# A change to a kernel

A Trainium2 kernel in Tile. Each change is traced through the code before it is run; then its result is given, and at the end why.

## The inputs

From the reference program:

~~~python
D_MODEL = 1024
BATCH = 1
SEQ = 256
DEPTH = 2
N_MIXERS = 2
N_A = (DEPTH + 1) // 2
N_B = DEPTH // 2
EPS = 1e-6
A_HEADS = 4
A_DQK = D_MODEL // 8
A_DV = D_MODEL // 4
A_CHUNK = 64
A_TOK = 2 * A_HEADS * A_DQK + 2 * A_HEADS * A_DV + 2 * A_HEADS
B_HEADS = 16
B_KV_HEADS = 2
B_GROUP = B_HEADS // B_KV_HEADS
B_HD = D_MODEL // 16
B_WINDOW = 128
B_BLOCK = 128
B_TOK = (B_HEADS + 2 * B_KV_HEADS) * B_HD
ROT_DIM = B_HD // 4
ROPE_THETA = 500000.0
N_MEM = 256
M_HEADS = 4
M_HD = D_MODEL // 8
M_Q = M_HEADS * M_HD
A_IN = A_TOK + M_Q
B_IN = B_TOK + M_Q
A_OUT = A_HEADS * A_DV + M_Q
B_OUT = B_HEADS * B_HD + M_Q
D_FF = 256 * ((8 * D_MODEL // 3 + 255) // 256)
kernel_name = 'hybrid_mlstm_swa_sink_memxattn_macaron'
_drawn_inputs = setup_inputs
def setup_inputs(seed: int = 0) -> dict:
    key = jax.random.key(seed)
    ks = jax.random.split(key, 32)
    f32 = jnp.float32
    def normal(k, shape, scale):
        return jax.random.normal(k, shape, f32) * scale
    def gain(k, shape):
        return 1.0 + 0.05 * jax.random.normal(k, shape, f32)
    x = normal(ks[0], (BATCH, SEQ, D_MODEL), 1.0)
    mem = normal(ks[1], (BATCH, N_MEM, D_MODEL), 1.0)
    start = jax.random.randint(ks[2], (BATCH, 1), 0, 4096, dtype=jnp.int32)
    positions = start + jnp.arange(SEQ, dtype=jnp.int32)[None, :]
    i_bias = normal(ks[3], (N_A, A_HEADS), 0.1)
    f_bias = jnp.linspace(3.0, 6.0, A_HEADS, dtype=f32)[None, :] + normal(ks[4], (N_A, A_HEADS), 0.1)
    return {
        'x': x,
        'mem': mem,
        'positions': positions,
        'mem_norm_g': gain(ks[5], (D_MODEL,)),
        'mem_w_kv': normal(ks[6], (D_MODEL, 2 * M_Q), D_MODEL ** -0.5),
        'ffn1_norm_g': gain(ks[7], (DEPTH, D_MODEL)),
        'ffn1_w_in': normal(ks[8], (DEPTH, D_MODEL, 2 * D_FF), D_MODEL ** -0.5),
        'ffn1_w_out': normal(ks[9], (DEPTH, D_FF, D_MODEL), 0.5 * D_FF ** -0.5),
        'mix_norm_g': gain(ks[10], (DEPTH, D_MODEL)),
        'ffn2_norm_g': gain(ks[11], (DEPTH, D_MODEL)),
        'ffn2_w_in': normal(ks[12], (DEPTH, D_MODEL, 2 * D_FF), D_MODEL ** -0.5),
        'ffn2_w_out': normal(ks[13], (DEPTH, D_FF, D_MODEL), 0.5 * D_FF ** -0.5),
        'xa_q_norm_g': gain(ks[14], (DEPTH, M_HD)),
        'xa_k_norm_g': gain(ks[15], (DEPTH, M_HD)),
        'a_w_in': normal(ks[16], (N_A, D_MODEL, A_IN), D_MODEL ** -0.5),
        'a_gate_b': jnp.concatenate([i_bias, f_bias], axis=-1),
        'a_h_norm_g': gain(ks[17], (N_A, A_HEADS * A_DV)),
        'a_w_out': normal(ks[18], (N_A, A_OUT, D_MODEL), 0.5 * A_OUT ** -0.5),
        'b_w_in': normal(ks[19], (N_B, D_MODEL, B_IN), D_MODEL ** -0.5),
        'b_q_norm_g': gain(ks[20], (N_B, B_HD)),
        'b_k_norm_g': gain(ks[21], (N_B, B_HD)),
        'b_sinks': normal(ks[22], (N_B, B_HEADS), 0.5),
        'b_w_out': normal(ks[23], (N_B, B_OUT, D_MODEL), 0.5 * B_OUT ** -0.5),
    }
def setup_inputs(seed=0):
    import zlib
    import numpy as np
    out = dict(_drawn_inputs(seed))
    spreads = {}
    factors = {'mem_norm_g': 8.0,
     'ffn1_norm_g': 3.611,
     'ffn2_norm_g': 4.008,
     'xa_q_norm_g': 8.0,
     'xa_k_norm_g': 8.0,
     'a_h_norm_g': 5.228,
     'b_q_norm_g': 23.267,
     'b_k_norm_g': 26.895,
     'b_sinks': 64.0}
    for name, (base, spread) in spreads.items():
        noise = np.random.default_rng([zlib.crc32(name.encode()), seed]).standard_normal(out[name].shape)
        drawn = base * np.exp(spread * noise) if base else spread * noise
        out[name] = __import__('jax').numpy.asarray(drawn.astype(out[name].dtype))
    for name, factor in factors.items():
        out[name] = (out[name] * factor).astype(out[name].dtype)
    return out
~~~

## The kernel

This version passes the check below. Parts that the changes do not touch are left out, as marked.

~~~python
import math
from contextlib import ExitStack
import numpy as np
import concourse.bass as bass
import concourse.tile as tile
from concourse import mybir
from concourse._compat import with_exitstack
F32 = mybir.dt.float32
F32R = mybir.dt.float32r
BF16 = mybir.dt.bfloat16
I32 = mybir.dt.int32
AF = mybir.ActivationFunctionType
ALU = mybir.AluOpType
AX = mybir.AxisListType
PSUM = bass.MemoryType.PSUM
P = 128
T = 256
D = 1024
FF = 2816
EPS = 1e-6
NEG = -1e30
ROT = 16
THETA = 500000.0
C_ID, C_FREQ, C_MASK, C_END = 0, 128, 136, 392
def constants():
    c = np.zeros((P, C_END), np.float32)
    i = np.arange(P)
    c[:, C_ID:C_ID + P] = np.eye(P)
    freq = (np.float32(THETA) ** (-np.arange(0, ROT, 2, dtype=np.float32) / np.float32(ROT))).astype(np.float32)
    c[:, C_FREQ:C_FREQ + 8] = freq
    q, k = i[:, None], i[None, :]
    c[:, C_MASK:C_MASK + P] = np.where(q <= k, 0.0, NEG)
    m = np.zeros((P, 3 * P), np.float32)
    m[:, :P] = np.where(k <= q, 0.0, NEG)
    m[:, P:2 * P] = np.where(k > q, 0.0, NEG)
    m[:, 2 * P:3 * P] = m[:, :P]
    return c, m
G_MEM, G_F1, G_MIX, G_F2, G_XQ, G_XK, G_AH, G_BQ, G_BK, G_END = 0, 8, 24, 40, 56, 58, 60, 68, 69, 70
LAT = dict(pieces=1, norm=7.5, norm_b=4.8, mnorm=2.4, x0=16.0, x0_b=7.5, mkeys=7.2, cross=9.5, cross_s=1.5,
           cross_m=3.7, cross_p=8.7, cross_o=3.0, gates=20.0, scores=2.2, scores_m=8.4, num=6.9, num_r=7.5,
           keys=5.5, keys_d=7.2, query=9.0, head=1.5, head_m=2.5, head_p=9.3, head_o=4.0)
WARM = 18
class Weave:
    def __init__(self):
        self.now, self.live, self.seq = 0.0, [], 0
    def spawn(self, chain, delay=0.0):
        self.live.append([self.now + delay, self.seq, chain])
        self.seq += 1
    def step(self, c):
        self.now = max(self.now, c[0])
        try:
            c[0] = self.now + next(c[2])
        except StopIteration:
            self.live.remove(c)
    def ready(self):
        c = [c for c in self.live if c[0] <= self.now]
        return min(c, key=lambda c: c[1]) if c else None
    def run(self, main):
        for need in main:
            while need is not None and not need():
                self.step(min(self.live, key=lambda c: (c[0], c[1])))
            c = self.ready()
            while c is not None:
                self.step(c)
                c = self.ready()
        while self.live:
            self.step(min(self.live, key=lambda c: (c[0], c[1])))
@with_exitstack
def tile_trunk(ctx: ExitStack, tc: tile.TileContext, a, out):
    nc = tc.nc
    seq = [0]
    def mk(pool, shape, dt, tag):
        seq[0] += 1
        return pool.tile(shape, dt, tag=tag, name=f"{tag}_{seq[0]}")
    def pool(name, bufs, **kw):
        return ctx.enter_context(tc.tile_pool(name=name, bufs=bufs, **kw))
    cst = pool("cst", 1)
    wv = Weave()
    xhp = pool("xhp", 4)
    xlp = pool("xlp", 4)
    up = pool("up", 31)
    vp = pool("vp", 2)
    wrp = pool("wrp", 5)
    whp = pool("whp", 8)
    wlp = pool("wlp", 8)
    tp = pool("tp", 7)
    sp = pool("sp", 2)
    ap1 = pool("ap1", 1)
    gp = pool("gp", 1)
    cp = pool("cp", 24)
    pb8 = pool("pb8", 8, space=PSUM)
    tt = nc.vector.tensor_tensor
    tabled = [None]
    def act(*args, **kw):
        ins = nc.scalar.activation(*args, **kw)
        if args[2] not in (AF.Copy, AF.Square):
            tabled[0] = ins
    def table(name):
        with tc.issue_after(tabled[0].ins):
            nc.scalar.preload_act_table_set(name)
    def unit(dt):
        return mk(up, [P, 2, T], dt, "u")
    def tmp():
        return mk(tp, [P, 2, T], F32, "t")
    def col():
        return mk(cp, [P, 16], F32, "col")
    def mo():
        return mk(pb8, [P, 512], F32, "bank")
    def halves(ps):
        return ps.rearrange("p (h t) -> p h t", h=2)
# ... lines 111 to 132 left out
    gqk = mk(cst, [P, 2], F32, "gqk")
    def late_constants():
        nc.gpsimd.dma_start(mask.rearrange("p a b -> p (a b)")[:, :3 * P], a["mask"])
        nc.gpsimd.dma_start(gbias, a["a_gate_b"][0].rearrange("(s h) -> h s", h=4))
        nc.gpsimd.dma_start(sink, a["b_sinks"][0].partition_broadcast(P))
        nc.gpsimd.dma_start(posi, a["positions"][0].rearrange("(h p) -> p h", p=P))
        nc.vector.tensor_copy(identb, ident)
        nc.vector.tensor_copy(maskb, mask.rearrange("p a b -> p (a b)")[:, :3 * P])
        for i, (n, r) in enumerate((("b_q_norm_g", G_BQ), ("b_k_norm_g", G_BK))):
            nc.gpsimd.dma_start(gblk[:, i], a[n][0, :ROT].partition_broadcast(P))
            nc.vector.tensor_copy(gcut[:, i:i + 1], g(r))
        for e in range(2):
            nc.vector.memset(gcut[e * 64:e * 64 + ROT], 1.0)
        nc.vector.tensor_scalar(nsink, sink, -1.0, None, op0=ALU.mult)
        tt(out=gqk, in0=gcol[:, G_XQ:G_XQ + 2], in1=gcol[:, G_XK:G_XK + 2], op=ALU.mult)
        return
        yield
    def g(i):
        return gcol[:, i:i + 1]
    pieces = [1]
    last = [None]
    def split(src, shape):
        hi = mk(whp, shape, F32R, "wh")
        lo = mk(wlp, shape, F32R, "wl")
        n = shape[1] // pieces[0]
        for i in range(pieces[0]):
            last[0] = nc.scalar.copy(hi[:, i * n:(i + 1) * n], src[:, i * n:(i + 1) * n])
            tt(out=lo[:, i * n:(i + 1) * n], in0=src[:, i * n:(i + 1) * n],
               in1=hi[:, i * n:(i + 1) * n].bitcast(F32), op=ALU.subtract)
        return hi, lo
    def wtile(src, nk, ncol=256):
        raw = mk(wrp, [P, nk, ncol], F32, "wr")
        nc.sync.dma_start(raw, src)
        return split(raw, [P, nk, ncol])
    def wcols(w, c0, kh):
        return wtile(w.rearrange("(k p) f -> p k f", p=P)[:, kh * 4:(kh + 1) * 4, c0:c0 + 256], 4)
    def mm3(ps, wh, wl, xh, xl, start, stop):
        nc.tensor.matmul(ps, wh, xh, start=start, stop=False, skip_group_check=True)
        nc.tensor.matmul(ps, wh, xl, start=False, stop=False, skip_group_check=True)
        nc.tensor.matmul(ps, wl, xh, start=False, stop=stop, skip_group_check=True)
        wv.now += 0.328
    def mmf(ps, lhsT, rhs, n, start=True, stop=True):
        nc.tensor.matmul(ps, lhsT, rhs, start=start, stop=stop, skip_group_check=True)
        wv.now += max(0.213, n * 0.00182)
    def transpose(ps, src):
        k = src.shape[0]
        nc.tensor.transpose(ps, src, ident[:k, :k])
        wv.now += 0.107
    def split_gain(src, gc, hi, lo):
        act(hi, src, AF.Copy, scale=gc)
        nc.vector.scalar_tensor_tensor(out=lo, in0=src, scalar=gc, in1=hi.bitcast(F32),
                                       op0=ALU.mult, op1=ALU.subtract)
    def split_plain(src, hi, lo):
        nc.scalar.copy(hi, src)
        tt(out=lo, in0=src, in1=hi.bitcast(F32), op=ALU.subtract)
    def rsqrt_cols(dst, src, n, scale):
        c = col()
        nc.vector.tensor_scalar(c[:, :n], src, scale, EPS, op0=ALU.mult, op1=ALU.add)
        nc.gpsimd.tensor_tensor(out=dst, in0=c[:, :n], in1=mhalf[:, :n], op=ALU.pow)
    def bcast_rows(ps, cols):
        for h in range(2):
            mmf(ps[:, h * P:(h + 1) * P], cols[:, h:h + 1].to_broadcast([P, P]), ident, P)
    def pair(x):
        return x.unsqueeze(1).to_broadcast([P, 2, T])
    class Norm:
        def __init__(self, gi, rows=True, half=True):
            self.gi, self.rows, self.half, self.rc = gi, rows, half, None
            self.done = False
            self.xT, self.xh, self.xl = [], [], []
        def put(self, xn):
            c2 = len(self.xT)
            hi, lo = mk(xhp, [P, 2, T], F32R, "xh"), mk(xlp, [P, 2, T], F32R, "xl")
            for m in range(2):
                split_gain(xn[:, m], g(self.gi + 2 * c2 + m), hi[:, m], lo[:, m])
            self.xh.append(hi)
            self.xl.append(lo)
            self.xT.append(xn)
            self.square(xn, c2 == 0)
            if c2 == 3:
                self.fold()
        def square(self, xn, first):
            if first:
                self.acc = mk(ap1, [P, 2, T], F32, "acc")
                act(self.acc, xn, AF.Square)
            else:
                sq = tmp()
                act(sq, xn, AF.Square)
                tt(out=self.acc, in0=self.acc, in1=sq, op=ALU.add)
        def fold(self):
            tt(out=self.acc[:, 0], in0=self.acc[:, 0], in1=self.acc[:, 1], op=ALU.add)
        def chain(self, gap=LAT['norm_b']):
            pc = mo()
            for h in range(2):
                mmf(pc[:, h:h + 1], self.acc[:, 0, h * P:(h + 1) * P], ones, 1)
            self.rc = mk(sp, [P, 2], F32, "rc")
            rsqrt_cols(self.rc, pc[:, 0:2], 2, 1.0 / D)
            if not self.rows:
                self.done = True
                return
            yield gap
            ps = mo()
            bcast_rows(ps, self.rc)
            self.rb = mk(sp, [P, T], F32, "rb")
            nc.scalar.copy(self.rb, ps[:, :T])
            if self.half:
                self.hrb = mk(sp, [P, T], F32, "hrb")
                act(self.hrb, ps[:, :T], AF.Copy, scale=0.5)
            self.done = True
        def ready(self):
            return self.done
    class Group:
        def __init__(self, w, c0, xh, xl, rows=False):
            self.ps, self.rows, self.xh, self.xl = halves(mo()), rows, xh, xl
            self.w, self.c0 = w, c0
        def first_part(self, wt):
            n = 4 // len(wt)
            for i, m, k in ((i, m, k) for q in range(len(wt)) for i in range(3) for m in range(2)
                            for k in range(q * n, q * n + n)):
                w = [t[:, k % (4 // len(wt)), m * P:(m + 1) * P] for t in wt[k * len(wt) // 4]]
                x = (self.xh, self.xl)[i == 1][k // 2][:, k % 2]
                s, mv = (w[i == 2], x) if not self.rows else (None, None)
                if self.rows:
                    ms = slice(m * P, (m + 1) * P)
                    s, mv = x[:, ms], wt[k * len(wt) // 4][i == 2][:, k % (4 // len(wt))]
                nc.tensor.matmul(self.ps[:, m], s, mv, start=i == 0 and m == 0 and k == 0, stop=False,
                                 skip_group_check=True)
                wv.now += 0.109
            yield
        def part(self, kh, wt=None):
            wt = wt or wcols(self.w, self.c0, kh)
            wt = wt if isinstance(wt, list) else [wt]
            for m in range(2):
                ms = slice(m * P, (m + 1) * P)
                for k in range(4):
                    kc = kh * 4 + k
                    h, l = self.xh[kc // 2][:, kc % 2], self.xl[kc // 2][:, kc % 2]
                    wh, wl = (w[:, k % (4 // len(wt))] for w in wt[k * len(wt) // 4])
                    if self.rows:
                        mm3(self.ps[:, m], h[:, ms], l[:, ms], wh, wl,
                            start=kc == 0 and m == 0, stop=kc == 7)
                    else:
                        mm3(self.ps[:, m], wh[:, ms], wl[:, ms], h, l,
                            start=kc == 0 and m == 0, stop=kc == 7)
                yield
        def all(self):
            for kh in range(2):
                yield from self.part(kh)
    def head_scales(rc, hd, scaled):
        c = mk(sp, [P, 4], F32, "qsc")
        nc.vector.scalar_tensor_tensor(out=c[:, 0:2], in0=rc, scalar=1.0 / hd, in1=rc, op0=ALU.mult, op1=ALU.mult)
        nc.vector.tensor_scalar_mul(c[:, 2:4], rc, hd ** -0.5 if scaled else 1.0)
        return c
    def head_norm(dst, src, n, hsc):
# ... lines 286 to 298 left out
        tt(out=dst.rearrange("p h (m d) -> p h m d", m=n), in0=src.rearrange("p h (m d) -> p h m d", m=n),
           in1=v[:, 8:8 + 2 * n].rearrange("p (h m) -> p h m", h=2).unsqueeze(3).to_broadcast([P, 2, n, hd]),
           op=ALU.mult)
    def turn(rows):
        ps = mo()
        for m in range(2):
            for h in range(2):
                transpose(ps[:, m * T + h * P:m * T + (h + 1) * P], rows[:, h, m * P:(m + 1) * P])
        return halves(ps)
    kT = [mk(cst, [P, 2, T], F32, f"kT{i}") for i in range(2)]
    vM = mk(cst, [P, 2, 512], F32, "vM")
    x0 = Norm(G_F1)
    def memory():
        idle = tmp().rearrange("p a b -> p (a b)")[:, :T].bitcast(BF16)
        nc.vector.memset(idle, 0.0)
        bank = mo()
        for i in range(WARM):
            nc.tensor.matmul(bank, idle[:, :P], idle, start=True, stop=True, skip_group_check=True)
        wkv = a["mem_w_kv"]
        mh, ml, wfirst = [], [], []
        for c2 in range(4):
            nc.sync.dma_start(memT[c2], a["memT"][:, 2 * c2:2 * c2 + 2])
            hi, lo = unit(F32R), unit(F32R)
            for m in range(2):
                split_gain(memT[c2][:, m], g(G_MEM + 2 * c2 + m), hi[:, m], lo[:, m])
            mh.append(hi)
            ml.append(lo)
            if c2 == 0:
                v = wkv.rearrange("(k p) f -> p k f", p=P)
                wfirst.append([wtile(v[:, k:k + 2, 0:256], 2) for k in (0, 2)])
            if c2 == 2:
                wfirst.append(wcols(wkv, 0, 1))
        norm = Norm(G_MEM, rows=False)
        def keys(gi, kr):
            nc.scalar.copy(kT[gi], turn(kr))
            return
            yield
        for gi in range(2):
            gr = Group(wkv, gi * 256, mh, ml, rows=True)
            for kh in range(2):
                if gi == 0 and kh == 0:
                    yield from gr.first_part(wfirst[0])
                else:
                    yield from gr.part(kh, wfirst[kh] if gi == 0 else None)
            if gi == 0:
                first = gr
                continue
            nc.sync.dma_start(con, a["con"])
            with tc.issue_after(last[0].ins):
                for c2 in range(4):
                    norm.square(memT[c2], c2 == 0)
            norm.fold()
            wv.spawn(norm.chain(), LAT['mnorm'])
            gv = Group(wkv, 512, mh, ml, rows=True)
            yield from gv.all()
            for c2 in range(4):
                nc.sync.dma_start(xT[c2], a["xT"][:, 2 * c2:2 * c2 + 2])
            yield norm.ready
            hsc = head_scales(norm.rc, P, False)
            for i, q in enumerate((first, gr)):
                kr = tmp()
                head_norm(kr, q.ps, 2, hsc)
                wv.spawn(keys(i, kr), LAT['mkeys'] + 1.5 * i)
        for gi in range(2):
            if gi == 0:
                gr = gv
            else:
                gr = Group(wkv, 768, mh, ml, rows=True)
                yield from gr.all()
            for h in range(2):
                act(vM[:, h, gi * 256:(gi + 1) * 256], gr.ps[:, h], AF.Copy, scale=norm.rc[:, h:h + 1])
            if gi == 0:
                with tc.issue_after(last[0].ins):
                    for c2 in range(4):
                        x0.put(xT[c2])
                wv.spawn(x0.chain(LAT['x0_b']), LAT['x0'])
    KG = [(0, 4), (4, 4), (8, 4), (12, 4), (16, 4), (20, 2)]
    def ffn_in(x, w_in, hh, hl, mid=None):
        def hidden(ps):
            t = tmp()
            for m in range(2):
                tt(out=t[:, m], in0=ps[m][:, :T], in1=x.rb, op=ALU.mult)
            act(t, t, AF.Silu)
            for m in range(2):
                tt(out=t[:, m], in0=t[:, m], in1=ps[m][:, T:], op=ALU.mult)
            hi, lo = unit(F32R), unit(F32R)
            split_plain(t, hi, lo)
            hh.append(hi)
            hl.append(lo)
        waiting = []
        for gi in range(11):
            ps = [mo(), mo()]
            for kh in range(2):
                for part in range(2):
                    wh, wl = wcols(w_in, part * FF + gi * 256, kh)
                    for m in range(2):
                        for k in range(4):
                            kc = kh * 4 + k
                            mm3(ps[m][:, part * T:(part + 1) * T],
                                wh[:, k, m * P:(m + 1) * P], wl[:, k, m * P:(m + 1) * P],
                                x.xh[kc // 2][:, kc % 2], x.xl[kc // 2][:, kc % 2],
                                start=kc == 0 and part == 0, stop=kc == 7)
                        yield
            waiting.append(ps)
            if gi == 0 and not x.done:
                continue
            yield x.ready
            for ps in waiting:
                hidden(ps)
            waiting.clear()
            if mid is not None and gi == 5:
                wv.spawn(mid())
    def ffn(x, w_in, w_out, nxt=None, mid=None):
        pieces[0] = 1
        hh, hl = [], []
        yield from ffn_in(x, w_in, hh, hl, mid)
        w = w_out.rearrange("(k p) f -> p k f", p=P)
        def products(ps, m, kg, wt, start):
            ms = slice(m * P, (m + 1) * P)
            for k in range(kg[1]):
                kc = kg[0] + k
                mm3(ps, wt[0][:, k, ms], wt[1][:, k, ms], hh[kc // 2][:, kc % 2], hl[kc // 2][:, kc % 2],
                    start=kc == 0 and start, stop=kc == 21)
        for c2 in range(4):
            wts = [(kg, w[:, kg[0]:kg[0] + kg[1], c2 * 256:(c2 + 1) * 256]) for kg in KG]
            if nxt is None and c2 == 3:
                wts = [(kg, wtile(src, kg[1])) for kg, src in wts]
                y = tmp()
                for m in range(2):
                    ps = mo()[:, :T]
                    for kg, wt in wts:
                        products(ps, m, kg, wt, True)
                        yield
                    tt(out=y[:, m], in0=ps, in1=x.hrb, op=ALU.mult)
                    tt(out=y[:, m], in0=y[:, m], in1=x.xT[c2][:, m], op=ALU.add)
                    nc.scalar.dma_start(out[:, 2 * c2 + m], y[:, m])
                return
            ps = mo()
            for kg, src in wts:
                wt = wtile(src, kg[1])
                for m in range(2):
                    products(ps[:, m * T:(m + 1) * T], m, kg, wt, m == 0)
                    yield
            t = tmp()
            tt(out=t, in0=halves(ps), in1=pair(x.hrb), op=ALU.mult)
            xn = unit(F32)
            tt(out=xn, in0=t, in1=x.xT[c2], op=ALU.add)
            if nxt is None:
                nc.scalar.dma_start(out[:, 2 * c2:2 * c2 + 2], xn)
            else:
                nxt.put(xn)
        wv.spawn(nxt.chain(), LAT['norm'])
    class Heads:
        def __init__(self):
            self.h, self.l, self.done = [None] * 6, [None] * 6, set()
        def tiles(self, i):
            if self.h[i] is None:
                self.h[i], self.l[i] = unit(F32R), unit(F32R)
            return self.h[i], self.l[i]
        def has(self, *kcs):
            return lambda: all(kc in self.done for kc in kcs)
    def cross_spawn(gr, gi, layer, hsc, ys):
        qn = unit(F32)
        head_norm(qn, gr.ps, 2, hsc)
        cell = []
        def queries():
            ps = turn(qn)
            qT = unit(F32)
            act(qT, ps, AF.Copy, scale=gqk[:, layer:layer + 1])
            cell.append(qT)
            for m in range(2):
                wv.spawn(head(m), LAT['cross_s'] + LAT['cross_m'] * m)
            return
            yield
        def head(m):
            hd, qT = gi * 2 + m, cell[0]
            hi, lo = ys.tiles(4 + gi)
            s = mo()
            for h in range(2):
                mmf(s[:, h * T:(h + 1) * T], qT[:, m, h * P:(h + 1) * P], kT[gi][:, m], T)
            sv = halves(s)
            c = col()
            nc.vector.tensor_reduce(out=c[:, 2:4], in_=sv, axis=AX.X, op=ALU.max, negate=True)
            p = unit(F32)
            for h in range(2):
# ... lines 484 to 495 left out
            for mc in range(2):
                mmf(o[:, :T], vM[:, mc, hd * P:(hd + 1) * P], pT[:, mc], T, mc == 0, mc == 1)
            split_plain(o[:, :T], hi[:, m], lo[:, m])
            ys.done.add(8 + hd)
        wv.spawn(queries(), LAT['cross'])
    def out_proj(x, w, order, late, ys, nxt):
        pss = [mo() for _ in range(4)]
        def wrow(kc):
            wh, wl = wtile(w[kc * P:(kc + 1) * P, :].rearrange("p (a b) -> p a b", a=4), 4)
            return wh.rearrange("p a b -> p (a b)"), wl.rearrange("p a b -> p (a b)")
        def one(kc, wt, m, start, stop):
            ms = slice(m * P, (m + 1) * P)
            mm3(pss[m // 2][:, (m % 2) * T:(m % 2 + 1) * T], wt[0][:, ms], wt[1][:, ms],
                ys.h[kc // 2][:, kc % 2], ys.l[kc // 2][:, kc % 2], start=start and m % 2 == 0, stop=stop)
        for i, kc in enumerate(order):
            yield ys.has(kc)
            wt = wrow(kc)
            for m in range(8):
                one(kc, wt, m, i == 0, False)
                if m == 3:
                    yield
            yield
        yield ys.has(*late)
        table("silu_and_others")
        wts = [wrow(kc) for kc in late]
        for c2 in range(4):
            for m in (2 * c2, 2 * c2 + 1):
                for i, kc in enumerate(late):
                    one(kc, wts[i], m, False, i == len(late) - 1)
            xn = unit(F32)
            tt(out=xn, in0=halves(pss[c2]), in1=x.xT[c2], op=ALU.add)
            nxt.put(xn)
            yield
        wv.spawn(nxt.chain(), 7.5)
    def mixer_a(x, nxt):
        w = a["a_w_in"][0]
# ... lines 532 to 535 left out
        def og_out(gr):
            t = unit(F32)
            tt(out=t, in0=gr.ps, in1=pair(x.rb), op=ALU.mult)
            act(t, t, AF.Sigmoid)
            og.append(t)
        g0, g1 = (Group(w, 2048 + i * 256, x.xh, x.xl) for i in range(2))
        for kh in range(2):
            for gr in (g0, g1):
                yield from gr.part(kh)
        g2 = Group(w, 2560, x.xh, x.xl)
        yield from g2.all()
        yield x.ready
        for gr in (g0, g1, g2):
            og_out(gr)
        gr = Group(w, 2816, x.xh, x.xl)
        yield from gr.all()
        og_out(gr)
        table("natural_log_exp_and_others")
        raw = mk(wrp, [P, 8, 8], F32, "wr")
        nc.sync.dma_start(raw, w.rearrange("(k p) f -> p k f", p=P)[:, :, 3072:3080])
        gh, gl = mk(whp, [P, 8, P], F32R, "wh"), mk(wlp, [P, 8, P], F32R, "wl")
        nc.vector.memset(gh.bitcast(F32), 0.0)
        nc.vector.memset(gl.bitcast(F32), 0.0)
        for s in range(2):
            src, dst = raw[:, :, s * 4:s * 4 + 4], slice(s * 32, s * 32 + 4)
            nc.scalar.copy(gh[:, :, dst], src)
            tt(out=gl[:, :, dst], in0=src, in1=gh[:, :, dst].bitcast(F32), op=ALU.subtract)
        ps = mo()
        for kc in range(8):
            mm3(ps[:, :T], gh[:, kc], gl[:, kc], x.xh[kc // 2][:, kc % 2], x.xl[kc // 2][:, kc % 2],
                start=kc == 0, stop=kc == 7)
        gt = [unit(F32) for _ in range(4)]
        ipre, fpre, ab, bc, av, gg, em, one = (gt[i // 2][0:4, i % 2] for i in range(8))
        nc.vector.memset(one, 1.0)
        nc.scalar.copy(ipre, ps[0:4, :T])
        nc.scalar.copy(fpre, ps[32:36, :T])
        tt(out=ipre, in0=ipre, in1=x.rb[0:4], op=ALU.mult)
        tt(out=fpre, in0=fpre, in1=x.rb[0:4], op=ALU.mult)
        nc.vector.tensor_scalar(ipre, ipre, gbias[:, 0:1], None, op0=ALU.add)
        nc.vector.tensor_scalar(fpre, fpre, gbias[:, 1:2], None, op0=ALU.add)
        nc.vector.scalar_tensor_tensor(out=ab, in0=fpre, scalar=-1.0, in1=fpre, op0=ALU.mult, op1=ALU.max)
        act(ab, ab, AF.Exp, scale=-1.0)
# ... lines 578 to 590 left out
        def gate_cols():
            pc = mo()
            for i, r in enumerate((av, em)):
                for h in range(2):
                    transpose(pc[:, (2 * i + h) * 4:(2 * i + h) * 4 + 4], r[:, h * P:(h + 1) * P])
            nc.vector.tensor_copy(acol, pc[:, :16])
            return
            yield
        wv.spawn(gate_cols(), LAT['gates'])
        hsc = head_scales(x.rc, P, True)
        for gi in range(2):
            gr = Group(w, 3080 + gi * 256, x.xh, x.xl, rows=True)
            yield from gr.all()
            cross_spawn(gr, gi, 0, hsc, ys)
        def scores(hd):
# ... lines 606 to 619 left out
        for gi in (0, 2, 1, 3):
            gr = Group(w, gi * 256, x.xh, x.xl)
            yield from gr.all()
            t = unit(F32)
            if gi < 2:
                for m in range(2):
                    nc.vector.scalar_tensor_tensor(out=t[:, m], in0=gr.ps[:, m], scalar=P ** -0.5, in1=x.rb,
                                                   op0=ALU.mult, op1=ALU.mult)
            else:
                tt(out=t, in0=gr.ps, in1=pair(x.rb), op=ALU.mult)
            qk[gi] = t
# ... lines 631 to 675 left out
    rope_s = mk(cst, [P, 2, 2, ROT], F32, "rope_s")
    def rope_tables():
        w16 = [mk(sp, [P, 2, 8], F32, f"rope{i}") for i in range(5)]
        ang, k, r, sn, cs = w16
# ... lines 680 to 685 left out
        c2 = float(np.float32(np.round((two_pi - c1) * 2 ** 20) / 2 ** 20))
# ... lines 687 to 701 left out
            def gain(o):
                return gblk[:, i, o:o + 8].unsqueeze(1).to_broadcast([P, 2, 8])
# ... lines 704 to 709 left out
        yield
    def rope(rows, n, i):
        v = rows.rearrange("p h (m d) -> p h m d", m=n)
        t, o = tmp().rearrange("p a b -> p (a b)"), 2 * n * ROT
        def part(k):
            return t[:, k * o:(k + 1) * o].rearrange("p (h m d) -> p h m d", h=2, m=n)
        def table(tb, a, b):
            return tb[:, i, :, a:b].unsqueeze(2).to_broadcast([P, 2, n, b - a])
        tt(out=part(0), in0=v[:, :, :, 0:ROT], in1=table(rope_c, 0, ROT), op=ALU.mult)
        tt(out=part(1)[:, :, :, 0:8], in0=v[:, :, :, 8:16], in1=table(rope_s, 0, 8), op=ALU.mult)
        tt(out=part(1)[:, :, :, 8:16], in0=v[:, :, :, 0:8], in1=table(rope_s, 8, 16), op=ALU.mult)
        tt(out=v[:, :, :, 0:ROT], in0=part(0), in1=part(1), op=ALU.add)
    def mixer_b(x, nxt):
        w = a["b_w_in"][0]
        pieces[0] = LAT['pieces']
# ... lines 725 to 727 left out
        def keys(kdr, vr):
            ps = turn(kdr)
            kd = unit(F32)
            act(kd, ps, AF.Copy, scale=gcut[:, 1:2])
            st.update(kd=kd, vr=vr, at=wv.now + LAT['keys_d'])
            return
            yield
        g0, g1 = Group(w, 1024, x.xh, x.xl, rows=True), Group(w, 1280, x.xh, x.xl, rows=True)
        for kh in range(2):
# ... lines 737 to 752 left out
        cross_spawn(gr, 1, 1, hsx, ys)
        def v22(x4):
            return x4.rearrange("p (h e) -> p h e", h=2)
        def queries(gi, qn):
            ps = turn(qn)
            qr = unit(F32)
            act(qr, ps, AF.Copy, scale=gcut[:, 0:1])
            for m in range(2):
                wv.spawn(head(2 * gi + m, qr), LAT['head'] + LAT['head_m'] * m)
            return
            yield
        def head(ch, qr):
            while wv.now < st.get("at", 1e9):
                yield 1.0
            kd, vr = st["kd"], st["vr"]
            m, j = ch % 2, ch // 4
            hi, lo = ys.tiles(ch // 2)
            c, d = col(), col()
            es = [slice(e * 64, (e + 1) * 64) for e in range(2)]
            sc = [mo(), mo()]
            for s in sc:
                nc.tensor.matmul(s[:, :384], identb, maskb[:, :384], start=True, stop=False, skip_group_check=True)
                wv.now += 0.16
            for cs, qs, ks in ((slice(0, P), slice(0, P), slice(0, P)), (slice(P, 384), slice(P, T), slice(0, T))):
                for e in range(2):
                    nc.tensor.matmul(sc[e][:, cs], qr[es[e], m, qs], kd[es[e], j, ks], start=False, stop=True,
                                     skip_group_check=True)
                wv.now += (cs.stop - cs.start) * 0.0017
            for e, s in enumerate(sc):
                nc.vector.tensor_reduce(out=c[:, e:e + 1], in_=s[:, :P], axis=AX.X, op=ALU.max, negate=True)
                nc.vector.tensor_reduce(out=c[:, 2 + e:3 + e], in_=s[:, P:384], axis=AX.X, op=ALU.max, negate=True)
            snk = nsink[:, 2 * ch:2 * ch + 2].unsqueeze(1).to_broadcast([P, 2, 2])
            tt(out=v22(c[:, 8:12]), in0=v22(c[:, 0:4]), in1=snk, op=ALU.min)
            tt(out=v22(c[:, 12:16]), in0=v22(c[:, 8:12]), in1=snk, op=ALU.subtract)
            p = [unit(F32).rearrange("p a b -> p (a b)") for _ in range(2)]
            for e in range(2):
                for h, cs in ((0, slice(0, P)), (1, slice(P, 384))):
                    i = 2 * h + e
                    act(p[e][:, cs], sc[e][:, cs], AF.Exp, bias=c[:, 8 + i:9 + i],
# ... lines 792 to 795 left out
            for e in range(2):
                for h, cs in ((0, slice(0, P)), (1, slice(P, 384))):
                    i = 2 * h + e
                    nc.vector.tensor_scalar(p[e][:, cs], p[e][:, cs], d[:, 12 + i:13 + i], None, op0=ALU.mult)
            yield LAT['head_p']
            pTs = []
            for e in range(2):
# ... lines 803 to 806 left out
                nc.scalar.copy(pT[:, :384], tps[:, :384])
                pTs.append(pT)
            yield LAT['head_o']
            o = mo()
            js = slice(j * 64, (j + 1) * 64)
            for i, cs, src in ((0, slice(0, T), slice(0, T)), (1, slice(P, T), slice(T, 384))):
                for e in range(2):
                    nc.tensor.matmul(o[es[e], cs], vr[:, i, js], pTs[e][:, src], start=i == 0, stop=i == 1,
                                     skip_group_check=True)
                wv.now += (cs.stop - cs.start) * 0.0017
            split_plain(o[:, :T], hi[:, m], lo[:, m])
            ys.done.add(ch)
        for gi in range(4):
            gr = Group(w, gi * 256, x.xh, x.xl, rows=True)
            yield from gr.all()
            qn = unit(F32)
            head_norm(qn, gr.ps, 4, hsq)
            rope(qn, 4, 0)
            wv.spawn(queries(gi, qn), LAT['query'])
        yield from out_proj(x, a["b_w_out"][0], [8, 9, 10, 11, 0, 1, 2, 3, 4, 5], [6, 7], ys, nxt)
    def program():
        yield from memory()
        x1, x2, x3 = Norm(G_MIX, half=False), Norm(G_F2), Norm(G_F1 + 8)
        x4, x5 = Norm(G_MIX + 8, rows=False), Norm(G_F2 + 8)
        yield from ffn(x0, a["ffn1_w_in"][0], a["ffn1_w_out"][0], x1, late_constants)
        yield from mixer_a(x1, x2)
        yield from ffn(x2, a["ffn2_w_in"][0], a["ffn2_w_out"][0], x3)
        yield from ffn(x3, a["ffn1_w_in"][1], a["ffn1_w_out"][1], x4, rope_tables)
        yield from mixer_b(x4, x5)
        yield from ffn(x5, a["ffn2_w_in"][1], a["ffn2_w_out"][1])
    with tc.manual_schedule(engines={mybir.EngineType.PE, mybir.EngineType.SP}):
        wv.run(program())
def by_chunk(rows):
    return np.ascontiguousarray(rows.T.reshape(8, P, -1).transpose(1, 0, 2))
def gain_columns(v):
    cols = [v[n].reshape(-1, P) for n in ("mem_norm_g", "ffn1_norm_g", "mix_norm_g", "ffn2_norm_g",
                                          "xa_q_norm_g", "xa_k_norm_g", "a_h_norm_g")]
    cols += [np.tile(v[n].reshape(1, 64), (1, 2)) for n in ("b_q_norm_g", "b_k_norm_g")]
    return np.ascontiguousarray(np.concatenate(cols).T)
_WHOLE = ("positions", "mem_w_kv", "ffn1_w_in", "ffn1_w_out", "ffn2_w_in", "ffn2_w_out",
          "a_w_in", "a_gate_b", "a_w_out", "b_w_in", "b_q_norm_g", "b_k_norm_g", "b_sinks", "b_w_out")
def kernel(**inputs):
    import concourse.bacc as _bacc
    from concourse.bass_utils import run_bass_kernel_spmd as _run
    nc = _bacc.Bacc("TRN2", target_bir_lowering=False, num_devices=1)
    v = {n: np.ascontiguousarray(x) for n, x in inputs.items()}
    con, mask = constants()
# ... lines 854 to 856 left out
    for name, x in ins.items():
        arrays[f"in_{name}_dram"] = x
        aps[name] = nc.dram_tensor(f"in_{name}_dram", x.shape, mybir.dt.from_np(x.dtype), kind="ExternalInput").ap()
    out = nc.dram_tensor("out_0_dram", (P, D // P, T), F32, kind="ExternalOutput").ap()
    aps["gd"] = nc.dram_tensor("gd_dram", (4, T), F32, kind="Internal").ap()
    with tile.TileContext(nc) as tc:
        tile_trunk(tc, aps, out)
    r = _run(nc, [arrays], core_ids=[0])
    return np.ascontiguousarray(r.results[0]["out_0_dram"].transpose(2, 1, 0)).reshape(1, T, D)
~~~

## The check

Each version is built for the chip and then run in the instruction-level simulator with its race detector on. The run must end, and the outputs must be finite and agree with the reference within bounds. A version can fail by a data race, a semaphore race, a deadlock, NaN or inf, wrong values, a read of memory that it has not written, or a refusal by the build. The simulator fills memory that was never written with NaN and refuses most reads of bytes that still belong to an earlier tile. Tile gives a tile its slot at its first write; tiles of one tag take their slots in the order in which the code first writes them, while other ready work may be reordered; a deadlock over slots is found when the kernel is built.

## Change 1, to the kernel above

~~~diff
--- before.py
+++ after.py
@@ -40,6 +40,8 @@
            cross_m=3.7, cross_p=8.7, cross_o=3.0, gates=20.0, scores=2.2, scores_m=8.4, num=6.9, num_r=7.5,
            keys=5.5, keys_d=7.2, query=9.0, head=1.5, head_m=2.5, head_p=9.3, head_o=4.0)
 WARM = 18
+XPAD = 80
+SIDE, TWOS, FOURS = 0, 1, 2
 class Weave:
     def __init__(self):
         self.now, self.live, self.seq = 0.0, [], 0
@@ -76,15 +78,13 @@
         return ctx.enter_context(tc.tile_pool(name=name, bufs=bufs, **kw))
     cst = pool("cst", 1)
     wv = Weave()
-    xhp = pool("xhp", 4)
-    xlp = pool("xlp", 4)
+    vp = pool("vp", 2)
     up = pool("up", 31)
-    vp = pool("vp", 2)
+    sp = pool("sp", 2)
+    xsp = pool("xsp", 1)
     wrp = pool("wrp", 5)
-    whp = pool("whp", 8)
-    wlp = pool("wlp", 8)
+    wp = pool("wp", 8)
     tp = pool("tp", 7)
-    sp = pool("sp", 2)
     ap1 = pool("ap1", 1)
     gp = pool("gp", 1)
     cp = pool("cp", 24)
@@ -151,9 +151,18 @@
         return gcol[:, i:i + 1]
     pieces = [1]
     last = [None]
+    lay = [SIDE]
+    def parts(shape):
+        t, n = mk(wp, [P, 2048], F32R, "w"), shape[1] * shape[2]
+        if lay[0] == SIDE:
+            return [t[:, o:o + n].rearrange("p (k f) -> p k f", k=shape[1]) for o in (0, 1024)]
+        c = 1 if lay[0] == TWOS else 4
+        v = t[:, :2 * n].rearrange("p (k g e c) -> p e k g c", k=shape[1], e=2, c=c)
+        return [v[:, e, :, :, 0] if c == 1 else v[:, e] for e in range(2)]
     def split(src, shape):
-        hi = mk(whp, shape, F32R, "wh")
-        lo = mk(wlp, shape, F32R, "wl")
+        hi, lo = parts(shape)
+        if lay[0] == FOURS:
+            src = src.rearrange("p k (g c) -> p k g c", c=4)
         n = shape[1] // pieces[0]
         for i in range(pieces[0]):
             last[0] = nc.scalar.copy(hi[:, i * n:(i + 1) * n], src[:, i * n:(i + 1) * n])
@@ -166,6 +175,9 @@
         return split(raw, [P, nk, ncol])
     def wcols(w, c0, kh):
         return wtile(w.rearrange("(k p) f -> p k f", p=P)[:, kh * 4:(kh + 1) * 4, c0:c0 + 256], 4)
+    def block(wt, k, m):
+        n = P // 4 if len(wt[0].shape) == 4 else P
+        return [w[:, k, m * n:(m + 1) * n] for w in wt]
     def mm3(ps, wh, wl, xh, xl, start, stop):
         nc.tensor.matmul(ps, wh, xh, start=start, stop=False, skip_group_check=True)
         nc.tensor.matmul(ps, wh, xl, start=False, stop=False, skip_group_check=True)
@@ -195,13 +207,21 @@
     def pair(x):
         return x.unsqueeze(1).to_broadcast([P, 2, T])
     class Norm:
-        def __init__(self, gi, rows=True, half=True):
-            self.gi, self.rows, self.half, self.rc = gi, rows, half, None
+        def __init__(self, gi, rows=True, half=True, at=64, mixed=False):
+            self.gi, self.rows, self.half, self.rc, self.at, self.mixed = gi, rows, half, None, at, mixed
             self.done = False
             self.xT, self.xh, self.xl = [], [], []
         def put(self, xn):
             c2 = len(self.xT)
-            hi, lo = mk(xhp, [P, 2, T], F32R, "xh"), mk(xlp, [P, 2, T], F32R, "xl")
+            if c2 == 0:
+                self.tile = mk(xsp, [P, 16 * T + XPAD], F32R, "xs")
+            if self.mixed:
+                c0 = self.at + 4 * c2 * T
+                v = self.tile[:, c0:c0 + 4 * T].rearrange("p (m t e) -> p e m t", m=2, e=2)
+                hi, lo = v[:, 0], v[:, 1]
+            else:
+                hi, lo = (self.tile[:, c0:c0 + 2 * T].rearrange("p (m t) -> p m t", m=2)
+                          for c0 in (self.at + 2 * c2 * T, self.at + (8 + 2 * c2) * T))
             for m in range(2):
                 split_gain(xn[:, m], g(self.gi + 2 * c2 + m), hi[:, m], lo[:, m])
             self.xh.append(hi)
@@ -373,7 +393,7 @@
                         x0.put(xT[c2])
                 wv.spawn(x0.chain(LAT['x0_b']), LAT['x0'])
     KG = [(0, 4), (4, 4), (8, 4), (12, 4), (16, 4), (20, 2)]
-    def ffn_in(x, w_in, hh, hl, mid=None):
+    def ffn_in(x, w_in, hh, hl, mid, mixed):
         def hidden(ps):
             t = tmp()
             for m in range(2):
@@ -382,20 +402,26 @@
             for m in range(2):
                 tt(out=t[:, m], in0=t[:, m], in1=ps[m][:, T:], op=ALU.mult)
             hi, lo = unit(F32R), unit(F32R)
-            split_plain(t, hi, lo)
-            hh.append(hi)
-            hl.append(lo)
+            if mixed:
+                us = [u.rearrange("p a b -> p (a b)").rearrange("p (t e) -> p e t", e=2) for u in (hi, lo)]
+                for m in range(2):
+                    split_plain(t[:, m], us[m][:, 0], us[m][:, 1])
+                hh.append([us[0][:, 0], us[1][:, 0]])
+                hl.append([us[0][:, 1], us[1][:, 1]])
+            else:
+                split_plain(t, hi, lo)
+                hh.append([hi[:, 0], hi[:, 1]])
+                hl.append([lo[:, 0], lo[:, 1]])
         waiting = []
         for gi in range(11):
             ps = [mo(), mo()]
             for kh in range(2):
                 for part in range(2):
-                    wh, wl = wcols(w_in, part * FF + gi * 256, kh)
+                    wt = wcols(w_in, part * FF + gi * 256, kh)
                     for m in range(2):
                         for k in range(4):
                             kc = kh * 4 + k
-                            mm3(ps[m][:, part * T:(part + 1) * T],
-                                wh[:, k, m * P:(m + 1) * P], wl[:, k, m * P:(m + 1) * P],
+                            mm3(ps[m][:, part * T:(part + 1) * T], *block(wt, k, m),
                                 x.xh[kc // 2][:, kc % 2], x.xl[kc // 2][:, kc % 2],
                                 start=kc == 0 and part == 0, stop=kc == 7)
                         yield
@@ -408,16 +434,17 @@
             waiting.clear()
             if mid is not None and gi == 5:
                 wv.spawn(mid())
-    def ffn(x, w_in, w_out, nxt=None, mid=None):
+    def ffn(x, w_in, w_out, nxt=None, mid=None, lays=(SIDE, SIDE), mixed=False):
         pieces[0] = 1
         hh, hl = [], []
-        yield from ffn_in(x, w_in, hh, hl, mid)
+        lay[0] = lays[0]
+        yield from ffn_in(x, w_in, hh, hl, mid, mixed)
+        lay[0] = lays[1]
         w = w_out.rearrange("(k p) f -> p k f", p=P)
         def products(ps, m, kg, wt, start):
-            ms = slice(m * P, (m + 1) * P)
             for k in range(kg[1]):
                 kc = kg[0] + k
-                mm3(ps, wt[0][:, k, ms], wt[1][:, k, ms], hh[kc // 2][:, kc % 2], hl[kc // 2][:, kc % 2],
+                mm3(ps, *block(wt, k, m), hh[kc // 2][kc % 2], hl[kc // 2][kc % 2],
                     start=kc == 0 and start, stop=kc == 21)
         for c2 in range(4):
             wts = [(kg, w[:, kg[0]:kg[0] + kg[1], c2 * 256:(c2 + 1) * 256]) for kg in KG]
@@ -447,6 +474,7 @@
                 nc.scalar.dma_start(out[:, 2 * c2:2 * c2 + 2], xn)
             else:
                 nxt.put(xn)
+        lay[0] = SIDE
         wv.spawn(nxt.chain(), LAT['norm'])
     class Heads:
         def __init__(self):
@@ -553,7 +581,7 @@
         table("natural_log_exp_and_others")
         raw = mk(wrp, [P, 8, 8], F32, "wr")
         nc.sync.dma_start(raw, w.rearrange("(k p) f -> p k f", p=P)[:, :, 3072:3080])
-        gh, gl = mk(whp, [P, 8, P], F32R, "wh"), mk(wlp, [P, 8, P], F32R, "wl")
+        gh, gl = parts([P, 8, P])
         nc.vector.memset(gh.bitcast(F32), 0.0)
         nc.vector.memset(gl.bitcast(F32), 0.0)
         for s in range(2):
@@ -826,14 +854,14 @@
         yield from out_proj(x, a["b_w_out"][0], [8, 9, 10, 11, 0, 1, 2, 3, 4, 5], [6, 7], ys, nxt)
     def program():
         yield from memory()
-        x1, x2, x3 = Norm(G_MIX, half=False), Norm(G_F2), Norm(G_F1 + 8)
-        x4, x5 = Norm(G_MIX + 8, rows=False), Norm(G_F2 + 8)
-        yield from ffn(x0, a["ffn1_w_in"][0], a["ffn1_w_out"][0], x1, late_constants)
+        x1, x2, x3 = Norm(G_MIX, half=False), Norm(G_F2), Norm(G_F1 + 8, at=0)
+        x4, x5 = Norm(G_MIX + 8, rows=False), Norm(G_F2 + 8, mixed=True)
+        yield from ffn(x0, a["ffn1_w_in"][0], a["ffn1_w_out"][0], x1, late_constants, (TWOS, TWOS))
         yield from mixer_a(x1, x2)
-        yield from ffn(x2, a["ffn2_w_in"][0], a["ffn2_w_out"][0], x3)
-        yield from ffn(x3, a["ffn1_w_in"][1], a["ffn1_w_out"][1], x4, rope_tables)
+        yield from ffn(x2, a["ffn2_w_in"][0], a["ffn2_w_out"][0], x3, None, (FOURS, FOURS))
+        yield from ffn(x3, a["ffn1_w_in"][1], a["ffn1_w_out"][1], x4, rope_tables, (TWOS, SIDE), True)
         yield from mixer_b(x4, x5)
-        yield from ffn(x5, a["ffn2_w_in"][1], a["ffn2_w_out"][1])
+        yield from ffn(x5, a["ffn2_w_in"][1], a["ffn2_w_out"][1], None, None, (SIDE, TWOS), True)
     with tc.manual_schedule(engines={mybir.EngineType.PE, mybir.EngineType.SP}):
         wv.run(program())
 def by_chunk(rows):
~~~

### Trace

**Step 1. The hunks, in order.**
- Constants: `XPAD = 80` and `SIDE, TWOS, FOURS = 0, 1, 2`.
- Pools: `xhp`, `xlp`, `whp`, `wlp` go; `xsp` (1 slot) and `wp` (8 slots) come; `vp` and `sp` move.
- `parts` and `split`: one `[P, 2048]` tile under tag `w` holds both halves of a weight.
- `block`: selects 128 columns for either shape of view.
- `Norm`: one `[P, 4176]` tile under tag `xs` holds all eight halves; `at` and `mixed` choose offsets.
- `ffn_in`: `mixed` interleaves hidden hi and lo within each `u` tile; `hh` and `hl` become lists of lists.
- `ffn`: new arguments `lays` and `mixed`; `lay[0]` is set twice and restored to `SIDE`.
- `mixer_a` gates: `parts([P, 8, P])` replaces the two `mk` calls.
- `program`: new arguments for the norms and the four ffn calls.

**Step 2. Space.** The old x pools held 2 × 4 × 2048 = 16384 bytes per partition; `xs` holds 4176 × 4 = 16704. The old weight pools held 2 × 8 × 4096 = 65536; `wp` holds 8 × 8192 = 65536. Growth is 320 bytes before padding. The whole total cannot be formed, since the constants, `gp` and `vp` tiles are partly left out.

**Step 3. `SIDE` weights.** For `wcols`, shape is `[P,4,256]`, n = 1024, so hi is 0:1024 and lo is 1024:2048, exactly the tile. For `wfirst`, nk = 2 and n = 512: hi 0:512, lo 1024:1536, disjoint. The gates use n = 8 × 128 = 1024, also exact. Under `SIDE`, `wrow` flattens `p a b -> p (a b)` on a contiguous view. Could `wrow` meet another layout? The first, third and fourth ffn calls have `nxt`, and `lay[0] = SIDE` runs before each returns. The fifth returns early without the reset, but it is the last statement of `program`. Closed.

**Step 4. `TWOS` weights.** `t[:, :2n]` with k = 4, e = 2, c = 1 gives g = 2048/8 = 256. Address = 512k + 2g + e. The view `v[:, e, :, :, 0]` is `[P,4,256]` with inner step 2. Hi takes even words and lo takes odd ones; k = 0, g = 0 gives words 0 and 1; k = 3, g = 255 gives 2046 and 2047. For group (20,2), n = 512, g = 256, and the last word is 1023. `block` sees three dimensions, so n = 128 and m = 1 selects columns 128:256. Values match the old slice.

**Step 5. `FOURS` weights.** c = 4 gives g = 2048/(4·2·4) = 64. Address = 512k + 8g + 4e + c. `src` becomes `[P,4,64,4]` through `(g c)`, matching hi `[P,4,64,4]`. Column f = 4g + c. `block` takes 32 groups from 32m, hence columns 128m to 128m+127. The stationary operand is `[P,32,4]` with steps 8 and 1: 128 columns in order. Is it legal? The partitions still come from dimension 0 and the later dimensions stay within the row, as the Trainium skill's page "SBUF — State Buffer" requires; its operand form is 4-D. The column count is 128 and the output still has 128 partitions and 256 columns. Whether the builder derives the column count from all free dimensions is not printed; that is residual doubt, not a shown fault. The split's `tensor_tensor` carries three free dimensions on each operand, the same count that `rope` already uses on `v[:, :, :, 0:ROT]`. The lo operand is fp32 after an equal-size bitcast, 4-byte aligned.

**Step 6. Strided operands.** `TWOS` gives stationary step 2. Does this change values? LDWEIGHTS reads an access pattern, and only the speed is layout dependent: a 16-byte SBUF line still has two hits at step 2 in 4-byte words. `nc.scalar.copy` and the subtraction write the strided view element by element into SBUF, so the PSUM narrow-write rule is not involved.

**Step 7. The slots of `w`.** Each tile now lives from its first write until the last of the three products. The old hi and lo tiles were taken and released in pairs, eight each; now there are eight shared ones. The greatest hold is the last ffn's `c2 == 3`: six groups. `out_proj` holds two late rows. The gate tile takes one. Nothing exceeds eight.

**Step 8. `Norm.put` offsets.** Unmixed, at = 64: hi at 64 + 512·c2, lo at 64 + 2048 + 512·c2. For c2 = 0: 64:576 and 2112:2624. For c2 = 3: 1600:2112 and 3648:4160, below 4176. x3 with at = 0 ends at 4096. Mixed x5: c0 = 64 + 1024·c2; c2 = 3 covers 3136:4160. `(m t e) -> p e m t` with m = 2, e = 2 gives t = 256; hi is `[P,2,256]` with step 2. Each read `x.xh[kc // 2][:, kc % 2]` covers words that `split_gain` wrote, for m = 0 and 1. The pad is never read.

**Step 9. Can the single `xs` slot deadlock?** x1's first write must follow release of x0's tile. Outside `put` itself, x0's halves are read only by `ffn_in`; x1's first `put` comes after product column c2 = 0 of the second projection. PE program order puts every such reader earlier, and no reader needs x1. The residual uses `x.xT`, which lives in other tiles. For x1 to x2, printed groups precede `out_proj`, where `nxt.put` begins; some mixer lines are left out, but spawned heads use `qn`, `kT`, scores and `ys`, not `xh`. x2 to x3 and x3 to x4 repeat the ffn case. x4 to x5 repeats the mixer case: all four query groups finish before `out_proj`. The old four-slot pools also required release of the preceding norm's halves at each first put. No cycle forms.

**Step 10. Hidden units when mixed.** `hi` and `lo` flatten to 512 words, then `(t e)` gives t = 256. `us[0]` in tile `hi` holds chunk 0's two halves, `us[1]` in tile `lo` chunk 1's. With `hh` = even views and `hl` = odd views, `hh[kc // 2][kc % 2]` gives chunk kc, for kc = 0, 11 and 21. Both words of each pair are written by `split_plain` before products. First writes keep the order hi, lo. The unmixed branch supplies lists of the same form, and `products` is the only printed reader. Closed.

**Step 11. Races between interleaved halves.** A PE read of hi may overlap in time with the DVE write of lo in one tile. Their words are disjoint; a tracker that uses enclosing ranges would only add waits, in program order. Tile supplies the hi-to-lo and write-to-read waits.

**Step 12. Arguments and PSUM.** The call for x2 passes `None` as `mid`; the last passes `None, None, (SIDE, TWOS), True`. x3 stays unmixed itself while its hidden units mix, which is consistent since the flags are independent. Start and stop flags keep their expressions, so the bank accumulation is unchanged.

**Step 13. Weighing.** The riskiest new access is the `FOURS` stationary operand `[P,32,4]`; `n = P // 4` closes its count and order. The `xs` slot is closed by all normalised reads preceding `nxt.put`. The forecast is a pass, with remaining doubt on the builder's acceptance of the new views and on the small space growth.

Verdict before the run: it passes the check (chance of passing: 83 in 100).

### Result

The version was refused by the build.

~~~text
AssertionError: matmul: the stationary operand (lhsT) lowers to [[2048, 128], [8, 32], [1, 4]], which must be a [K, M] pattern with exactly one free dimension (got 3 dims including the partition dim); slice or rearrange lhsT so its free dims merge (the compiler back end: "RHS AP can only have one free dimension")
  line 861, in program: yield from ffn(x2, a["ffn2_w_in"][0], a["ffn2_w_out"][0], x3, None, (FOURS, FOURS))
  line 441, in ffn: yield from ffn_in(x, w_in, hh, hl, mid, mixed)
  line 424, in ffn_in: mm3(ps[m][:, part * T:(part + 1) * T], *block(wt, k, m),
  line 182, in mm3: nc.tensor.matmul(ps, wh, xh, start=start, stop=False, skip_group_check=True)
~~~

## Trying a fix

The message refuses a stationary operand that lowers to `[[2048, 128], [8, 32], [1, 4]]`. `parts` under `FOURS` puts column 4g + c at word 512k + 8g + 4e + c. `block` takes 32 groups, step 8, of four words, step 1. The gap after each four words belongs to the other half, so the two free dimensions cannot merge, while the builder wants exactly one. The arguments `(FOURS, FOURS)` of the x2 call, with c = 4, set it off at line 424; `products` would meet it too. A repair must give each 128-column block one constant step. Swapping the call to `TWOS` would do, but abandons the third layout. Grouping hi of both m, then lo of both, keeps four-word groups: column 128m + j at 512k + 4j + 2e + m.

~~~diff
--- before.py
+++ after.py
@@ -157,11 +157,13 @@
         if lay[0] == SIDE:
             return [t[:, o:o + n].rearrange("p (k f) -> p k f", k=shape[1]) for o in (0, 1024)]
-        c = 1 if lay[0] == TWOS else 4
-        v = t[:, :2 * n].rearrange("p (k g e c) -> p e k g c", k=shape[1], e=2, c=c)
-        return [v[:, e, :, :, 0] if c == 1 else v[:, e] for e in range(2)]
+        if lay[0] == TWOS:
+            v = t[:, :2 * n].rearrange("p (k g e) -> p e k g", k=shape[1], e=2)
+        else:
+            v = t[:, :2 * n].rearrange("p (k j e m) -> p e k m j", k=shape[1], e=2, m=2)
+        return [v[:, e] for e in range(2)]
     def split(src, shape):
         hi, lo = parts(shape)
         if lay[0] == FOURS:
-            src = src.rearrange("p k (g c) -> p k g c", c=4)
+            src = src.rearrange("p k (m j) -> p k m j", m=2)
         n = shape[1] // pieces[0]
         for i in range(pieces[0]):
@@ -177,6 +179,7 @@
         return wtile(w.rearrange("(k p) f -> p k f", p=P)[:, kh * 4:(kh + 1) * 4, c0:c0 + 256], 4)
     def block(wt, k, m):
-        n = P // 4 if len(wt[0].shape) == 4 else P
-        return [w[:, k, m * n:(m + 1) * n] for w in wt]
+        if len(wt[0].shape) == 4:
+            return [w[:, k, m] for w in wt]
+        return [w[:, k, m * P:(m + 1) * P] for w in wt]
     def mm3(ps, wh, wl, xh, xl, start, stop):
         nc.tensor.matmul(ps, wh, xh, start=start, stop=False, skip_group_check=True)
~~~

Each `FOURS` block now has one free dimension, 128 columns at step 4, in the order of the output partitions. With k = 4 the last word is 2047; with k = 2 it is 1023, so hi and lo stay disjoint and no space is added. The split writes three free dimensions, as before. The remaining risk is a fault hidden behind this one, in the mixed views of x5 or the hidden units, or in total space. Chance of passing: 82 in 100.

The patched version passed the check.

The patch cures the fault for the check: the build took the step-4 stationary slices and the run passed; it was not run on a chip. It adds no wait. It gives up the four-word run: "keeps four-word groups" is wrong, since change 1 laid four words of hi then four of lo, and the patch lays two then two. "Swapping the call to `TWOS` would do" was not run. The printed code shows no other place to mend.

## Why change 1 failed

The deciding rule comes from the build's message: the stationary operand of a matmul may have only one free dimension. `mm3` passes a weight view there as `wh` or `wl`. Before the change, hi and lo had tiles of their own, so `m * P:(m + 1) * P` cut 128 contiguous columns. `TWOS` keeps one uniform step, and the build got past that call.

On a chip. The build refuses this version, so no program exists and nothing reaches a chip.

The trace in hindsight. Step 5 went wrong. It formed the right pattern, "The stationary operand is `[P,32,4]` with steps 8 and 1", and then argued legality from the general 4-D operand form and the total of 128 columns. The general form does not show what lhsT of a matmul may be. Step 5 left "Whether the builder derives the column count from all free dimensions" as residual doubt, and step 13 forecast a pass on `n = P // 4`, which closes only count and order.

The missing test was whether the two free dimensions merge: 4 × 1 is not 8, so they do not, while the printed stationary slices of the kernel before the change reduce to one free dimension. The patched version restores that with a uniform step of 4.

Step 9 also overstates the old pools. With four slots, a first `put` needed only the oldest pair released, whereas one `xs` slot needs all of the preceding norm's halves released. Its conclusion about the printed ffn reads still stands.

Step 3 miscounts the calls. `program` has four ffn calls: the first three have `nxt` and reset `lay[0]`, and the fourth, not a fifth, returns early. Its conclusion that `wrow` meets only `SIDE` still stands.

The last sentence of step 5 names the wrong operand. In `split` the bitcast is on hi, which the subtraction reads as `in1`; `lo` is written as F32R without a bitcast. The alignment is not affected.

To carry over. When a layout change interleaves matmul weights, reduce each stationary slice to step and count pairs and check that its free dimensions merge into one. A uniform step of 2 or 4 does; groups of 4 at step 8 do not.
